# A change to a kernel

A Trainium2 kernel in raw Bass. Each change is traced through the code before it is run; then its result is given, and at the end why.

## The inputs

From the reference program:

~~~python
D_MODEL = 1024
BATCH = 1
SEQ = 256
DEPTH = 2
CHUNK = 64
D_MIX = D_MODEL
D_LRU = D_MIX // 2
LRU_BLOCKS = 8
LRU_BLOCK = D_LRU // LRU_BLOCKS
CONV_WIDTH = 4
LRU_C = 8.0
D_ATTN = D_MIX - D_LRU
HEAD_DIM = 64
N_Q_HEADS = D_ATTN // HEAD_DIM
N_KV_HEADS = 2
Q_PER_KV = N_Q_HEADS // N_KV_HEADS
D_KV = N_KV_HEADS * HEAD_DIM
WINDOW = 128
WINDOW_CHUNKS = WINDOW // CHUNK
BAND = WINDOW_CHUNKS * CHUNK
ROT_DIM = HEAD_DIM // 4
ROPE_THETA = 500000.0
MASK_VALUE = -1e30
OFF_GATE = D_LRU
OFF_Q = 2 * D_LRU
OFF_K = OFF_Q + D_ATTN
OFF_V = OFF_K + D_KV
D_IN = OFF_V + D_KV
D_FF = 2816
N_EXPERTS = 8
TOP_K = 2
D_FF_EXPERT = 2816
MOE_BLOCK = 256
N_DENSE = (DEPTH + 1) // 2
N_MOE = DEPTH // 2
DEEPNORM_ALPHA = (2 * DEPTH) ** 0.25
DEEPNORM_BETA = (8 * DEPTH) ** -0.25
LN_EPS = 1e-5
kernel_name = 'hybrid_rglru_swa_moe_deepnorm'
F32 = jnp.float32
~~~

The reference program's inputs, by name, type and shape:

~~~text
x: float32 [1, 256, 1024]
ln1_g: float32 [2, 1024]
ln1_b: float32 [2, 1024]
w_in: float32 [2, 1024, 1792]
conv_w: float32 [2, 4, 512]
conv_b: float32 [2, 512]
lru_wa: float32 [2, 8, 64, 64]
lru_ba: float32 [2, 512]
lru_wx: float32 [2, 8, 64, 64]
lru_bx: float32 [2, 512]
lru_lambda: float32 [2, 512]
attn_sink: float32 [2, 8]
w_out: float32 [2, 1024, 1024]
ln2_g: float32 [2, 1024]
ln2_b: float32 [2, 1024]
ffn_w_gate: float32 [1, 1024, 2816]
ffn_w_up: float32 [1, 1024, 2816]
ffn_w_down: float32 [1, 2816, 1024]
router_w: float32 [1, 1024, 8]
router_b: float32 [1, 8]
exp_w_gate: float32 [1, 8, 1024, 2816]
exp_w_up: float32 [1, 8, 1024, 2816]
exp_w_down: float32 [1, 8, 2816, 1024]
~~~

## The kernel

This version passes the check below. Parts that the changes do not touch are left out, as marked.

~~~python
from contextlib import ExitStack
import numpy as np
import concourse.bass as bass
from concourse import mybir
F32 = mybir.dt.float32
F32R = mybir.dt.float32r
I32 = mybir.dt.int32
U32 = mybir.dt.uint32
ALU = mybir.AluOpType
ACT = mybir.ActivationFunctionType
AX = mybir.AxisListType.X
P = 128
T = 256
NT = T // P
D = 1024
KT = D // P
DEPTH = 2
DLRU = 512
CT = DLRU // P
TAPS = 4
HD = 64
NH = 8
NKV = 2
CH = 64
ROT = 16
F = 2816
FC = 256
NCH = F // FC
NE = 8
ALPHA = float((2 * DEPTH) ** 0.25)
EPS = 1e-5
BIG = 1.0e6
PW = 2048
RING = 11
SPLIT = 3
HW = PW // 2
MIXP = 11
FFP = 3 * NCH
STREAM = 2 * MIXP + FFP
NPIECE = STREAM + NE * FFP
FFORDER = [("A", 0), ("B", 0)]
for _c in range(1, NCH):
    FFORDER += [("A", _c), ("B", _c), ("D", _c - 1)]
FFORDER += [("D", NCH - 1)]
STEP = {kc: i for i, kc in enumerate(FFORDER)}
H_AT = {STEP[("B", c)] + 1: c for c in range(NCH)}
T_AFTER = {(STEP[("A", 1)] if c == 0 else STEP[("D", c - 1)]): c for c in range(NCH - 1)}
HT_AT = {i + 1: c for i, c in T_AFTER.items()}
T_MID = STEP[("D", NCH - 2)]
SCAT_AFTER = {3: 0, 6: 1}
ACC_AT = {4: 0, 7: 1}
ST_AFTER = 8
ST_AT = 9
S_AT = 11
GATHER_AFTER = {14: 0, 17: 1}
XG_AT = FFP - 1
WARM = {"start": 8, "norm": 18, "rank": 10, "slots": 10}
POOL_PIECES = (MIXP + 1, MIXP + FFP + 1)
CHANW = TAPS * CT + 4 * CT
PARW = CHANW + 2 * NH
class Steps:
    def __init__(self, eng, sem):
        self.eng, self.sem, self.base, self.k = eng, sem, 0, 0
    def link(self, ins):
        self.mark(ins)
        self.settle()
    def mark(self, ins):
        self.k += 1
        ins.then_inc(self.sem, 1)
    def settle(self):
        self.eng.wait_ge(self.sem, self.base + self.k)
def build(nc, W, x_d, par_d, wbd_d, gb_d, cst_d, rt_d, out_d):
    with ExitStack() as ctx:
        def sb(name, shape, dt=F32):
            return ctx.enter_context(nc.sbuf_tensor(name, shape, dt))
        def sem(name):
            return ctx.enter_context(nc.semaphore(name))
# ... lines 78 to 85 left out
        ident = sb("ident", [P, P])
# ... lines 87 to 91 left out
        mv = sb("mv", [P, NT, 2])
        rstd = sb("rstd", [P, NT])
        njob_i = sb("njob_i", [P, 1], I32)
        junk = sb("junk", [P, 8])
        with nc.sbuf_tensor("scr", [P, 10384], F32) as scr:
# ... lines 97 to 99 left out
        S = sb("S", [P, NT, P], F32R)
        ST = sb("ST", [P, NT, P], F32R)
# ... lines 102 to 105 left out
        acc = sb("acc", [P, NT, D])
# ... lines 107 to 111 left out
        def region(first, n, pat=None, **kw):
            r = scr[:, first:first + n]
            return r.rearrange(pat, **kw) if pat else r
# ... lines 115 to 117 left out
        tmp = region(1024, 1024, pat="p (c t) -> p c t", c=CT)
        uc = region(2064, 1024, pat="p (c t) -> p c t", c=CT)
        ri = region(3088, 2048, pat="p (g c t) -> p g c t", g=2, c=CT)
# ... lines 121 to 125 left out
        gb = region(6160, 2048, pat="p (a n) -> p a n", a=2)
# ... lines 127 to 139 left out
        def small(first, n, pat=None, **kw):
            r = msc[:, first:first + n]
            return r.rearrange(pat, **kw) if pat else r
# ... lines 143 to 158 left out
        y32 = raw[:, RING - 1, 0:D]
        gbx = x[:, :, :]
        bank = ctx.enter_context(nc.psum_tensor("bank", [P, 8, 512], F32))
        raw_in = [sem(f"raw_in{s}") for s in range(RING)]
# ... lines 163 to 166 left out
        used = sem("piece_used")
        x_in = [sem(f"x_in{t}") for t in range(NT)]
        ident_in = sem("ident_in")
        cs_in = sem("cs_in")
        par_in = sem("par_in")
        wbd_in = sem("wbd_in")
        gb_in = sem("gb_in")
        rt_in = sem("rt_in")
        warm_rdy = sem("warm_rdy")
        x_rdy = sem("x_rdy")
        xT_ps = sem("xT_ps")
        xTh_rdy = sem("xTh_rdy")
        xTl_rdy = sem("xTl_rdy")
        u_sb = sem("u_sb")
        uc_rdy = sem("uc_rdy")
        qkv_sb = sem("qkv_sb")
        gate_ps = sem("gate_ps")
        sig_rdy = sem("sig_rdy")
        gelu_rdy = sem("gelu_rdy")
# ... lines 186 to 190 left out
        at_rdy = sem("at_rdy")
        v_rdy = sem("v_rdy")
        sq_rdy = sem("sq_rdy")
        ylru_rdy = sem("ylru_rdy")
        yh_rdy = sem("yh_rdy")
# ... lines 196 to 211 left out
        var_rdy = sem("var_rdy")
# ... lines 213 to 231 left out
        st_ps = sem("st_ps")
        st_sb = sem("st_sb")
        yl_sb = sem("yl_sb")
        sc_ps = sem("sc_ps")
        acc_rdy = sem("acc_rdy")
        dve_step = sem("dve_step")
        dve_tail = sem("dve_tail")
        yh_last = sem("yh_last")
        out_done = sem("out_done")
        block = ctx.enter_context(nc.Block())
        SB = (0, 1, 7, 6)
        LB = (7, 1, 0, 6)
        def xbank(t, g):
            return 6 * t + g
        @block.sync
        def _(sp):
            sp.dma_start(x[:, 0, :], x_d[0]).then_inc(x_in[0], 16)
            sp.dma_start(ident[:], cst_d[:, 0:P]).then_inc(ident_in, 16)
            sp.dma_start(raw[:, 0, 0:HW], W[0][:, 0:HW]).then_inc(first_in, 16)
            sp.dma_start(x[:, 1, :], x_d[1]).then_inc(x_in[1], 16)
            sp.dma_start(raw[:, 0, HW:PW], W[0][:, HW:PW]).then_inc(raw_in[0], 16)
            for s in range(1, RING):
                sp.dma_start(raw[:, s, :], W[s]).then_inc(raw_in[s], 16)
            rounds = NPIECE // RING
            with sp.Fori(1, rounds) as r:
                for s in range(RING):
                    sp.wait_ge(lo_rdy, r * (2 * RING) + 2 * (s + 1 - RING))
                    sp.dma_start(raw[:, s, :], W[bass.ds(r * RING + s, 1)].rearrange("a p n -> (a p) n")
                                 ).then_inc(raw_in[s], 16)
            sp.wait_ge(tab_rdy, 1)
            njob = sp.value_load(njob_i[0:1, 0:1], min_val=NE, max_val=2 * NE)
            with sp.If(njob > NE):
                with sp.Fori(rounds, njob * (FFP // RING) + STREAM // RING) as r:
                    for s in range(RING):
                        sp.wait_ge(lo_rdy, r * (2 * RING) + 2 * (s + 1 - RING))
                        sp.dma_start(raw[:, s, :],
                                     W[bass.ds(r * RING + (s - NE * FFP), 1)].rearrange("a p n -> (a p) n")
                                     ).then_inc(raw_in[s], 16)
            for s in range(2):
                sp.wait_ge(lo_rdy, njob * (2 * FFP) + 2 * (STREAM + s + 1 - RING))
                sp.dma_start(raw[:, s, :], W[STREAM + s]).then_inc(raw_in[s], 16)
            for t in range(NT):
                for n in range(2):
                    sp.wait_ge(x_rdy, 2 * ((2 * DEPTH - 1) * NT + t) + n + 1)
                    sp.dma_start(out_d[t][:, n * 512:(n + 1) * 512],
                                 acc[:, t, n * 512:(n + 1) * 512]).then_inc(out_done, 16)
            sp.wait_ge(out_done, 16 * 2 * NT)
        @block.gpsimd
        def _(pool):
            pool.dma_start(par[:], par_d).then_inc(par_in, 16)
            pool.dma_start(cs[:], cst_d[:, P:P + 64].rearrange("p (t a n) -> p t a n", t=NT, a=2)).then_inc(cs_in, 16)
            def low(p):
                for h in range(2):
                    pool.wait_ge(hi_rdy, 2 * p + h + 1)
                    nc.gpsimd.tensor_tensor(wlo[:, p % SPLIT, h * HW:(h + 1) * HW], raw[:, p % RING, h * HW:(h + 1) * HW],
                                            whi[:, p % SPLIT, h * HW:(h + 1) * HW].bitcast(F32),
                                            ALU.subtract).then_inc(pool_lo, 1)
            for l in range(DEPTH):
                if l:
                    pool.wait_ge(x_rdy, 4 * l * NT)
                pool.dma_start(scr[:, 0:1024], wbd_d[l]).then_inc(wbd_in, 16)
                if l == DEPTH - 1:
                    pool.wait_ge(ylru_rdy, 2 * DEPTH)
                    pool.dma_start(rtab[:], rt_d).then_inc(rt_in, 16)
                pool.wait_ge(pt_ps, 4 * (l + 1))
                pool.dma_start(gb.rearrange("p a n -> p (a n)"), gb_d[2 * l]).then_inc(gb_in, 16)
                if l == 0:
                    low(POOL_PIECES[0])
                pool.wait_ge(x_rdy, 2 * NT * (2 * l + 1))
                if l == 0:
                    pool.dma_start(gb.rearrange("p a n -> p (a n)"), gb_d[1]).then_inc(gb_in, 16)
                    low(POOL_PIECES[1])
                else:
                    pool.wait_ge(acc0_rdy, NT)
                    pool.dma_start(gbx.rearrange("p a n -> p (a n)"), gb_d[3]).then_inc(gb_in, 16)
        @block.tensor
        def _(pe):
            def piece(p, h=1):
                if p in POOL_PIECES:
                    pe.wait_ge(pool_lo, 2 * POOL_PIECES.index(p) + h + 1)
                else:
                    pe.wait_ge(lo_rdy, 2 * p + h + 1)
            def transpose_x(ph, t):
                for g in range(2):
                    if ph == 0:
                        pe.wait_ge(x_in[t], 16)
                        pe.wait_ge(ident_in, 16)
                    else:
                        pe.wait_ge(x_rdy, 2 * (NT * (ph - 1) + t) + g + 1)
                    for k in range(4):
                        last = nc.tensor.transpose(bank[:, xbank(t, g), k * P:(k + 1) * P],
                                                   x[:, t, (4 * g + k) * P:(4 * g + k + 1) * P], ident[:])
                    last.then_inc(xT_ps, 1)
            def keep_warm(n, b):
                for _ in range(n):
                    nc.tensor.matmul(bank[:, b, :], ah[:, 4 * T:4 * T + P], ah[:, 4 * T:4 * T + 512],
                                     start=True, stop=True)
            def split_ready(ph, t, g):
                pe.wait_ge(xTl_rdy, 4 * ph + 2 * t + g + 1)
            def three(out, sh, sl, mh, ml, first, last):
                nc.tensor.matmul(out, sh, mh, start=first, stop=False, skip_group_check=True)
                nc.tensor.matmul(out, sh, ml, start=False, stop=False, skip_group_check=True)
                return nc.tensor.matmul(out, sl, mh, start=False, stop=last, skip_group_check=True)
            def mixer(l):
                p0 = l * (MIXP + FFP)
                def wslot(p):
                    s = p % SPLIT
                    return (whi[:, s, :].rearrange("p (k n) -> p k n", k=KT),
                            wlo[:, s, :].rearrange("p (k n) -> p k n", k=KT))
                def channels(p, b):
                    piece(p)
                    wh, wl = wslot(p)
                    for c in range(2):
                        for k in range(KT):
                            last = three(bank[:, b, c * T:(c + 1) * T], wh[:, k, c * P:(c + 1) * P],
                                         wl[:, k, c * P:(c + 1) * P], xTh[:, k, :], xTl[:, k, :], k == 0, k == KT - 1)
                            if c and k % 4 == 3:
                                last.then_inc(used, 1)
                def rows(p, b, t, first=False):
                    wh, wl = wslot(p)
                    for k in range(KT):
                        if k % 4 == 0:
                            if first:
                                split_ready(2 * l, t, k // 4)
                            piece(p, k // 4)
                        last = three(bank[:, b, t * 256:(t + 1) * 256], xTh[:, k, t * P:(t + 1) * P],
                                     xTl[:, k, t * P:(t + 1) * P], wh[:, k, :], wl[:, k, :], k == 0, k == KT - 1)
                        if t == NT - 1 and k % 4 == 3:
                            last.then_inc(used, 1)
                def gates(cp):
                    pe.wait_ge(wbd_in, 16 * (l + 1))
                    pe.wait_ge(uc_rdy, CT * l + 2 * cp + 2)
                    for g in range(2):
                        b = cp if g == 0 else 7 - cp
                        for c in range(2):
                            last = nc.tensor.matmul(bank[:, b, c * T:(c + 1) * T], wbd[:, g, 2 * cp + c, :],
                                                    uc[:, 2 * cp + c, :], start=True, stop=True)
                        last.then_inc(gate_ps, 1)
# ... lines 370 to 383 left out
                def heads(j):
                    return lambda t, k: (xTh[:, 2 * j + k, t * P:(t + 1) * P], xTl[:, 2 * j + k, t * P:(t + 1) * P])
# ... lines 386 to 453 left out
            def down(p, act_t, first, last_piece, t):
                for k in range(2):
                    piece(p, k)
                    last = downmm(p % SPLIT, k, act_t(t, k), first and k == 0, last_piece and k == 1, t)
                    if t == NT - 1:
                        last.then_inc(used, 1)
                if last_piece and t == 0:
                    last.then_inc(y0_ps, 1)
# ... lines 462 to 475 left out
            def gate_up(slot, half, k, th, tl, t, b):
                wh = whi[:, slot, k * 512:(k + 1) * 512]
                wl = wlo[:, slot, k * 512:(k + 1) * 512]
                kk = 4 * half + k
                return three(bank[:, b, :], th[:, kk, t * P:(t + 1) * P], tl[:, kk, t * P:(t + 1) * P],
                             wh, wl, kk == 0, kk == KT - 1)
            def transpose_h(src, nt):
                for t in range(nt):
                    for k in range(2):
                        last = nc.tensor.transpose(bank[:, 6 + t, k * P:(k + 1) * P], src(t, k), ident[:])
                last.then_inc(hT_ps, 1)
            def dense():
                def gate_up_tile(i, half, t):
                    for k in range(4):
                        if k % 2 == 0:
                            piece(MIXP + i, k // 2)
                        last = gate_up((MIXP + i) % SPLIT, half, k, xTh, xTl, t, t)
                        if i == 1 and t == 0:
                            if k == 1:
                                transpose_x(1, 1)
                            if k == 3:
                                last.then_inc(gu0_ps, 1)
                        if t == NT - 1 and k % 2:
                            last.then_inc(used, 1)
                def turn_h(c):
                    pe.wait_ge(h_rdy, NT * (c + 1))
                    if c:
                        pe.wait_ge(hTl_rdy, c)
                    transpose_h(lambda t, k: hs[:, t, k * P:(k + 1) * P], NT)
# ... lines 505 to 529 left out
            def gather(b):
                for k in range(4):
                    kk = 4 * b + k
                    for n, (t, a) in enumerate(((0, xnh), (0, xnl), (1, xnh), (1, xnl))):
                        last = nc.tensor.matmul(bank[:, 4 + b, k * P:(k + 1) * P], a[:, t, kk * P:(kk + 1) * P],
                                                S[:, t, :], start=(n == 0), stop=(n == 3))
                last.then_inc(xg_ps, 1)
            def scatter(t, n, b):
                nc.tensor.matmul(bank[:, b, :], ST[:, t, :], yh[:, n * 512:(n + 1) * 512], start=True, stop=False)
                nc.tensor.matmul(bank[:, b, :], ST[:, t, :], yl[:, n * 512:(n + 1) * 512], start=False,
                                 stop=True).then_inc(sc_ps, 1)
            def router():
# ... lines 542 to 554 left out
                for t in range(NT):
                    pe.wait_ge(lgT_sb, t + 1)
                    nc.tensor.transpose(bank[:, 3, 3 * NE + 2 * t * NE:3 * NE + 2 * (t + 1) * NE],
                                        lgs[0:2 * NE, t * P:(t + 1) * P], ident[0:2 * NE, 0:2 * NE]).then_inc(lg_ps, 1)
                keep_warm(WARM["rank"], 4)
                pe.wait_ge(mk_rdy, 1)
# ... lines 561 to 579 left out
                def turn_h(c):
                    pe.wait_ge(h_rdy, j * NCH + (sb0 + c + 1))
                    pe.wait_ge(hTl_rdy, j * NCH + (hb + c))
                    transpose_h(lambda t, k: he[:, k * P:(k + 1) * P], 1)
# ... lines 584 to 629 left out
        def _(act):
            def hi_half(p, h):
                if p == 0 and h == 0:
                    act.wait_ge(first_in, 16)
                elif p == 0 or h == 0:
                    act.wait_ge(raw_in[p % RING], 16 * (p // RING + 1))
                if p >= SPLIT:
                    act.wait_ge(used, 2 * (p - SPLIT) + h + 1)
                nc.scalar.activation(whi[:, p % SPLIT, h * HW:(h + 1) * HW], raw[:, p % RING, h * HW:(h + 1) * HW],
                                     ACT.Copy).then_inc(hi_rdy, 1)
            def hi(p):
                for h in range(2):
                    hi_half(p, h)
            def split_x(ph, t):
                for g in range(2):
                    act.wait_ge(xT_ps, 4 * ph + 2 * t + g + 1)
                    nc.scalar.activation(xTh[:, 4 * g:4 * g + 4, t * P:(t + 1) * P],
                                         bank[:, xbank(t, g), :].rearrange("p (k t) -> p k t", k=4),
                                         ACT.Copy).then_inc(xTh_rdy, 1)
            def std(ph, split):
                nc.scalar.activation(junk[:, ph:ph + 1], ident[:, 0:1], ACT.Sqrt)
                for t in range(NT):
                    act.wait_ge(var_rdy, NT * ph + t + 1)
                    nc.scalar.activation(rstd[:, t:t + 1], mv[:, t, 1:2], ACT.Sqrt).then_inc(std_rdy, 1)
                    if split:
                        split_x(ph + 1, t)
                    if ph == 2:
                        act.wait_ge(x_rdy, 2 * (2 * NT + t + 1))
                        nc.scalar.activation(xnh[:, t, :], x[:, t, :], ACT.Copy).then_inc(xn_h, 1)
                        act.wait_ge(lgT_ps, t + 1)
                        nc.scalar.activation(lgs[0:2 * NE, t * P:(t + 1) * P], bank[0:2 * NE, 2, t * P:(t + 1) * P],
                                             ACT.Copy).then_inc(lgT_sb, 1)
            def mixer(l):
                p0 = l * (MIXP + FFP)
                if l == 0:
                    act.wait_ge(nsp_rdy, 1)
                    nc.scalar.activation(nsp[:, 2], nsp[:, 1], ACT.Exp, scale=-1.0).then_inc(nsp_e, 1)
# ... lines 667 to 669 left out
                    hi_half(0, 1)
                    hi(1)
                hi(p0 + 2)
                def rows_out(j, b, o):
                    act.wait_ge(used, 2 * (p0 + j + 1))
                    nc.scalar.activation(qkv[:, :, o * 256:(o + 1) * 256],
                                         bank[:, b, :].rearrange("p (t n) -> p t n", t=NT),
                                         ACT.Copy).then_inc(qkv_sb, 1)
                    hi(p0 + j + 3)
                def sigmoids(cp):
                    for g in range(2):
                        b = cp if g == 0 else 7 - cp
                        act.wait_ge(gate_ps, 4 * l + 2 * cp + g + 1)
                        for c in range(2):
                            o = TAPS * CT + (1 + g) * CT + 2 * cp + c
                            last = nc.scalar.activation(ri[:, g, 2 * cp + c, :], bank[:, b, c * T:(c + 1) * T],
                                                        ACT.Sigmoid, bias=par[:, l, o:o + 1])
                        last.then_inc(sig_rdy, 1)
                rows_out(0, 2, 0)
                for j in range(2):
                    act.wait_ge(used, 2 * (p0 + j + 2))
                    nc.scalar.activation(up[:, 2 * j:2 * j + 2, TAPS:TAPS + T],
                                         bank[:, j, :].rearrange("p (c t) -> p c t", c=2), ACT.Copy).then_inc(u_sb, 1)
                    hi(p0 + 4 + j)
                rows_out(3, 3, 1)
                sigmoids(0)
                rows_out(4, 4, 2)
                sigmoids(1)
                act.wait_ge(nsp_rdy, 2)
                act.wait_ge(sig_rdy, 4 * (l + 1))
                for c in range(CT):
                    nc.scalar.activation(avec[:, c, :], ri[:, 0, c, :], ACT.Exp, scale=nsp[:, 0, l, c:c + 1])
                for c in range(CT):
                    last = nc.scalar.activation(tmp[:, c, :], ri[:, 0, c, :], ACT.Tanh, scale=nsp[:, 1, l, c:c + 1])
                last.then_inc(at_rdy, 1)
                hi(p0 + 8)
                def gelu(j):
                    act.wait_ge(used, 2 * (p0 + 6 + j))
                    nc.scalar.activation(gel[:, 2 * j:2 * j + 2, :],
                                         bank[:, 5 + j, :].rearrange("p (c t) -> p c t", c=2),
                                         ACT.Gelu_apprx_tanh).then_inc(gelu_rdy, 1)
                act.wait_ge(v_rdy, l + 1)
                nc.scalar.activation(ri[:, 0], tmp[:], ACT.Sqrt).then_inc(sq_rdy, 1)
                for b in range(2):
                    act.wait_ge(qT_ps, 3 * l + b + 1)
                    nc.scalar.activation(qT[:, 2 * b:2 * b + 2, :], bank[:, 3 + b, :].rearrange("p (r t) -> p r t", r=2),
                                         ACT.Copy).then_inc(qT_sb, 1)
                act.wait_ge(qT_ps, 3 * l + 3)
                nc.scalar.activation(kT[:, :, CH:CH + T], bank[:, 2, :].rearrange("p (g t) -> p g t", g=NKV),
                                     ACT.Copy).then_inc(qT_sb, 1)
                gelu(0)
                act.wait_ge(used, 2 * (p0 + 7))
                for g in range(2):
                    act.wait_ge(ylru_rdy, 2 * l + g + 1)
                    nc.scalar.activation(xTh[:, 2 * g:2 * g + 2, :], tmp[:, 2 * g:2 * g + 2, :],
                                         ACT.Copy).then_inc(yh_rdy, 1)
                    if g == 0:
                        gelu(1)
                hi(p0 + 9)
                for b in range(4):
                    act.wait_ge(s_max, 5 * l + b + 1)
                    for r in range(4):
                        n = 4 * b + r
                        last = nc.scalar.activation(pr[:, b, r, :], bank[:, SB[b], r * P:(r + 1) * P], ACT.Exp,
                                                    bias=sm[:, 1, n:n + 1], scale=0.125, accum_out=sm[:, 2, n:n + 1])
                    last.then_inc(s_exp, 1)
                    if b == 0:
                        act.wait_ge(s_max, 5 * l + 5)
# ... lines 738 to 746 left out
                for j in range(3):
                    hi(p0 + 10 + j)
                if l == DEPTH - 1:
                    act.wait_ge(rt_in, 16)
                    nc.scalar.activation(rw2[:, :, 0, :], rw.rearrange("p (k e) -> p k e", k=KT),
# ... lines 752 to 754 left out
                def high_h(c):
                    act.wait_ge(hT_ps, c + 1)
                    nc.scalar.activation(hbuf[c % 2][0], bank[:, 6:8, 0:FC], ACT.Copy).then_inc(hTh_rdy, 1)
# ... lines 758 to 781 left out
            for t in range(NT):
                nc.scalar.activation(acc[:, t, :], x[:, t, :], ACT.Copy, scale=ALPHA).then_inc(acc0_rdy, 1)
            def split_rows(j):
                for b in range(2):
                    act.wait_ge(xg_ps, 2 * j + (b + 1))
                    nc.scalar.activation(xgh[:, 4 * b:4 * b + 4], bank[:, 4 + b, :].rearrange("p (k s) -> p k s", k=4),
                                         ACT.Copy).then_inc(xgh_rdy, 1)
# ... lines 789 to 793 left out
                def high_h(c):
                    act.wait_ge(hT_ps, j * NCH + (hb + c + 1))
                    nc.scalar.activation(hth[:, c % 2, :], bank[:, 6, 0:FC], ACT.Copy).then_inc(hTh_rdy, 1)
                def silu(c):
                    act.wait_ge(used, j * (2 * FFP) + 2 * (STREAM + STEP[("B", c)] + 1))
                    act.wait_ge(hT_ps, j * NCH + (hb + c))
                    nc.scalar.activation(he[:], bank[:, c % 2, 0:FC], ACT.Silu).then_inc(silu_rdy, 1)
# ... lines 801 to 831 left out
        def _(dve):
            chain = Steps(dve, dve_step)
            link = chain.link
            V = nc.vector
            def lo_half(p, h):
                after_pool = h == 0 and p - 1 in POOL_PIECES
                if after_pool:
                    dve.wait_ge(pool_lo, 2 * POOL_PIECES.index(p - 1) + 2)
                dve.wait_ge(hi_rdy, 2 * p + h + 1)
                V.tensor_tensor(wlo[:, p % SPLIT, h * HW:(h + 1) * HW], raw[:, p % RING, h * HW:(h + 1) * HW],
                                whi[:, p % SPLIT, h * HW:(h + 1) * HW].bitcast(F32),
                                ALU.subtract).then_inc(lo_rdy, 3 if after_pool else 1)
            def lo(p):
                for h in range(2):
                    lo_half(p, h)
            def split_x(ph, t):
                for g in range(2):
                    dve.wait_ge(xTh_rdy, 4 * ph + 2 * t + g + 1)
                    V.tensor_tensor(xTl[:, 4 * g:4 * g + 4, t * P:(t + 1) * P],
                                    bank[:, xbank(t, g), :].rearrange("p (k t) -> p k t", k=4),
                                    xTh[:, 4 * g:4 * g + 4, t * P:(t + 1) * P].bitcast(F32),
                                    ALU.subtract).then_inc(xTl_rdy, 1)
            def low_x(t):
                dve.wait_ge(xn_h, t + 1)
                V.tensor_tensor(xnl[:, t, :], x[:, t, :], xnh[:, t, :].bitcast(F32), ALU.subtract).then_inc(xn_l, 1)
            def norm(ph, last_piece):
                src, g2 = (acc, gbx) if ph == 3 else (x, gb)
                def residual(t):
                    if t == 0:
                        dve.wait_ge(y0_ps, ph + 1)
                    else:
                        dve.wait_ge(used, 2 * last_piece)
                    marks = []
                    for n in range(2):
                        sl = x[:, t, n * 512:(n + 1) * 512]
                        V.scalar_tensor_tensor(sl, sl, ALPHA, bank[:, 2 + 2 * t + n, :], ALU.mult,
                                               ALU.add).then_inc(chain.sem, 1)
                        chain.k += 1
                        marks.append(chain.base + chain.k)
                    return marks
                def stats(t, marks):
                    for n in range(2):
                        if marks:
                            dve.wait_ge(chain.sem, marks[n])
                        V.bn_stats(bnst[:, t, n, :], src[:, t, n * 512:(n + 1) * 512]).then_inc(chain.sem, 1)
                        chain.k += 1
                    dve.wait_ge(chain.sem, chain.base + chain.k)
                    link(V.bn_aggr(mv[:, t, :], bnst[:, t].rearrange("p a b -> p (a b)")))
                    V.tensor_scalar_add(mv[:, t, 1:2], mv[:, t, 1:2], EPS).then_inc(var_rdy, 1)
                def scale(t):
                    dve.wait_ge(gb_in, 16 * (ph + 1))
                    marks = []
                    for n in range(2):
                        sl = src[:, t, n * 512:(n + 1) * 512]
                        V.scalar_tensor_tensor(sl, sl, mv[:, t, 0:1], g2[:, 0, n * 512:(n + 1) * 512],
                                               ALU.subtract, ALU.mult).then_inc(chain.sem, 1)
                        chain.k += 1
                        marks.append(chain.base + chain.k)
                    dve.wait_ge(std_rdy, NT * ph + t + 1)
                    link(V.reciprocal(rstd[:, t:t + 1], rstd[:, t:t + 1]))
                    for n in range(2):
                        sl = src[:, t, n * 512:(n + 1) * 512]
                        dve.wait_ge(chain.sem, marks[n])
                        V.scalar_tensor_tensor(sl, sl, rstd[:, t:t + 1], g2[:, 1, n * 512:(n + 1) * 512],
                                               ALU.mult, ALU.add).then_inc(x_rdy, 1)
                if ph == 3:
                    return stats, scale
                stats(0, residual(0))
                scale(0)
                marks = residual(1)
                split_x(ph + 1, 0)
                stats(1, marks)
                scale(1)
                if ph == 2:
                    low_x(0)
                split_x(ph + 1, 1)
                if ph == 2:
                    low_x(1)
            def softplus():
                dve.wait_ge(par_in, 16)
                lam = par[:, :, TAPS * CT + 3 * CT:TAPS * CT + 4 * CT]
                link(V.tensor_scalar(nsp[:, 0], lam, -1.0, None, ALU.mult))
                V.tensor_tensor(nsp[:, 1], nsp[:, 0], lam, ALU.max).then_inc(nsp_rdy, 1)
            def softplus_series():
                dve.wait_ge(nsp_e, 1)
                y, s, s2, q = nsp[:, 2], nsp[:, 3], nsp[:, 4], nsp[:, 1]
                link(V.tensor_scalar(s2, y, 2.0, None, ALU.add))
                link(V.reciprocal(s2, s2))
                link(V.tensor_tensor(s, y, s2, ALU.mult))
                link(V.tensor_tensor(s2, s, s, ALU.mult))
# ... lines 922 to 929 left out
            def mixer(l):
# ... lines 931 to 937 left out
                chain.k += 3
                dve.wait_ge(dve_step, chain.base + chain.k)
                if l == 0:
                    softplus()
# ... lines 942 to 950 left out
                for j in range(2):
                    dve.wait_ge(u_sb, 2 * l + j + 1)
                    for tap in range(TAPS):
                        for c in (2 * j, 2 * j + 1):
                            w = pl[:, tap * CT + c:tap * CT + c + 1]
                            src = up[:, c, 1 + tap:1 + tap + T]
                            if tap == 0:
                                V.tensor_scalar(uc[:, c, :], src, w, pl[:, TAPS * CT + c:TAPS * CT + c + 1],
                                                ALU.mult, ALU.add).then_inc(chain.sem, 1)
                                chain.k += 1
                            else:
                                dve.wait_ge(chain.sem, chain.base + chain.k - 1)
                                ins = V.scalar_tensor_tensor(uc[:, c, :], src, w, uc[:, c, :], ALU.mult, ALU.add)
                                if tap == TAPS - 1:
                                    ins.then_inc(uc_rdy, 1)
                                    if c % 2 == 0:
                                        dve.wait_ge(chain.sem, chain.base + chain.k)
                                else:
                                    ins.then_inc(chain.sem, 1)
# ... lines 970 to 980 left out
                for t in range(NT):
                    link(V.tensor_tensor(heads[:, t, :, 0:8], ropa[:, t, :, 0:8], ropb[:, t, :, 8:16], ALU.subtract))
                    link(V.tensor_tensor(heads[:, t, :, 8:16], ropa[:, t, :, 8:16], ropb[:, t, :, 0:8], ALU.add))
                    for g in range(NKV):
                        src = qkv[:, t, 512 + g * HD:512 + (g + 1) * HD].unsqueeze(1).broadcast_to([P, 2, HD])
                        link(V.tensor_copy(kd[:, t, g, :].rearrange("p (a d) -> p a d", a=2), src))
                link(V.tensor_copy(vo[:], qkv[:, :, 640:768]))
                link(V.tensor_copy(ve[0:CH, :, :], qkv[0:CH, :, 640:768]))
                V.tensor_copy(ve[CH:P, 1, :], qkv[CH:P, 0, 640:768]).then_inc(rope_rdy, 1)
                lo(p0 + 7)
                dve.wait_ge(sig_rdy, 4 * (l + 1))
                link(V.tensor_tensor(ri[:, 1], ri[:, 1], uc[:], ALU.mult))
                dve.wait_ge(at_rdy, l + 1)
                link(V.tensor_tensor(ri[:, 0], avec[:], avec[:], ALU.mult))
                V.scalar_tensor_tensor(tmp.rearrange("p c t -> p (c t)"), ri[:, 0].rearrange("p c t -> p (c t)"), 1.0,
                                       tmp.rearrange("p c t -> p (c t)"), ALU.add, ALU.mult).then_inc(v_rdy, 1)
                lo(p0 + 8)
                def low_y(g):
                    dve.wait_ge(yh_rdy, 4 * l + g + 1)
                    V.tensor_tensor(xTl[:, 2 * g:2 * g + 2, :], tmp[:, 2 * g:2 * g + 2, :],
                                    xTh[:, 2 * g:2 * g + 2, :].bitcast(F32), ALU.subtract).then_inc(yl_rdy, 1)
                dve.wait_ge(sq_rdy, l + 1)
                link(V.tensor_tensor(ri[:, 1], ri[:, 1], ri[:, 0], ALU.mult))
                for g in range(2):
                    for c in (2 * g, 2 * g + 1):
                        V.tensor_tensor_scan(tmp[:, c, :], avec[:, c, :], ri[:, 1, c, :], 0.0, ALU.mult,
                                             ALU.add).then_inc(chain.sem, 1)
                        chain.k += 1
                    if g:
                        low_y(0)
                    dve.wait_ge(chain.sem, chain.base + chain.k)
                    dve.wait_ge(gelu_rdy, 2 * l + g + 1)
                    V.tensor_tensor(tmp[:, 2 * g:2 * g + 2, :], tmp[:, 2 * g:2 * g + 2, :], gel[:, 2 * g:2 * g + 2, :],
                                    ALU.mult).then_inc(ylru_rdy, 1)
                sink = pl[:, CHANW:CHANW + 16]
                for b in range(4):
                    if b == 1:
                        low_y(1)
                    sc = bank[:, SB[b], :].rearrange("p (r k) -> p r k", r=4)
                    dve.wait_ge(s_ps, 4 * l + b + 1)
                    if b < 2:
                        link(V.memset(sc[0:CH, :, CH:P], -8.0e30))
                    m = sm[:, 0, 4 * b:4 * b + 4]
                    link(V.tensor_reduce(m, sc, AX, ALU.max))
                    link(V.scalar_tensor_tensor(m, m, 0.125, sink[:, 4 * b:4 * b + 4], ALU.mult, ALU.max))
                    V.tensor_scalar(sm[:, 1, 4 * b:4 * b + 4], m, -1.0, None, ALU.mult).then_inc(s_max, 1)
                V.tensor_tensor(sm[:, 3, :], sink, sm[:, 0, :], ALU.subtract).then_inc(s_max, 1)
                lo(p0 + 9)
                dve.wait_ge(es_rdy, l + 1)
                for b in range(4):
                    dve.wait_ge(s_exp, 4 * l + b + 1)
                    d = sm[:, 2, 4 * b:4 * b + 4]
                    link(V.tensor_tensor(d, d, sm[:, 3, 4 * b:4 * b + 4], ALU.add))
                    link(V.reciprocal(d, d))
                    V.tensor_tensor(pr[:, b], pr[:, b], d.unsqueeze(2).broadcast_to([P, 4, P]),
                                    ALU.mult).then_inc(p_rdy, 1)
                if l == DEPTH - 1:
                    V.memset(ST[:].bitcast(F32), 0.0).then_inc(st_sb, 1)
                    chain.mark(V.memset(wt[:], 0.0))
                    link(V.memset(ps_[:], 4 * BIG))
                for g in range(2):
                    dve.wait_ge(yh_rdy, 4 * l + 3 + g)
                    V.tensor_tensor(xTl[:, 4 + 2 * g:6 + 2 * g, :], bank[:, g, :].rearrange("p (r t) -> p r t", r=2),
                                    xTh[:, 4 + 2 * g:6 + 2 * g, :].bitcast(F32), ALU.subtract).then_inc(yl_rdy, 1)
                for j in range(2):
                    lo(p0 + 10 + j)
                if l == DEPTH - 1:
                    dve.wait_ge(rw_h, 1)
                    V.tensor_tensor(rw2[:, :, 1, :], rw.rearrange("p (k e) -> p k e", k=KT),
                                    rw2[:, :, 0, :].bitcast(F32), ALU.subtract).then_inc(rw_l, 1)
                norm(2 * l, p0 + MIXP)
            def dense():
                def low_h(c):
                    dve.wait_ge(hTh_rdy, c + 1)
                    hh, hl = hbuf[c % 2]
                    V.tensor_tensor(hl, bank[:, 6:8, 0:FC], hh.bitcast(F32), ALU.subtract).then_inc(hTl_rdy, 1)
                for i in range(FFP):
                    tiles = [0] if i == 0 else [] if i not in H_AT else range(0 if H_AT[i] else 1, NT)
# ... lines 1059 to 1082 left out
            chain.settle()
            V.tensor_tensor(tw[:, 0, :], mx8[:, :, 1], mx8[:, :, 0], ALU.subtract).then_inc(tw_in, 1)
            link(V.tensor_copy(ixf[:], ix8[:].bitcast(U32)))
            for a in range(2):
                for t in range(NT):
                    chain.mark(V.tensor_scalar(oh[:, a, t, :], iota[:, 0:NE], ixf[:, t, a:a + 1], None, ALU.is_equal))
            chain.settle()
            V.tensor_tensor(mk[:], oh[:, 0], oh[:, 1], ALU.add).then_inc(mk_rdy, 1)
            dve.wait_ge(mk_rdy, 1)
            link(V.tensor_scalar(far[:], mk[:], -BIG, BIG, ALU.mult, ALU.add))
# ... lines 1093 to 1110 left out
            def one_hot(j):
                link(V.tensor_copy(pc.unsqueeze(2), ps_[:, :, bass.ds(j, 1)]))
                for t in range(NT):
                    ins = V.tensor_scalar(S[:, t, :], iota, pc[:, t:t + 1], None, ALU.is_equal)
                ins.then_inc(S_rdy, 1)
            def split_rows(j):
                for b in range(2):
                    dve.wait_ge(xgh_rdy, 2 * j + (b + 1))
                    V.tensor_tensor(xgl[:, 4 * b:4 * b + 4], bank[:, 4 + b, :].rearrange("p (k s) -> p k s", k=4),
                                    xgh[:, 4 * b:4 * b + 4].bitcast(F32), ALU.subtract).then_inc(xgl_rdy, 1)
            def add_up(count, t, n, b):
                dve.wait_ge(sc_ps, count)
                sl = acc[:, t, n * 512:(n + 1) * 512]
                V.scalar_tensor_tensor(sl, bank[:, b, :], wc[:, t:t + 1], sl, ALU.mult, ALU.add).then_inc(acc_rdy, 1)
            one_hot(0)
            tables()
# ... lines 1127 to 1133 left out
            LINKS = 2
            with dve.Fori(0, njob) as j:
                chain.base, chain.k = j * LINKS + c0, 0
                def make_h(c):
                    dve.wait_ge(silu_rdy, j * NCH + (sb0 + c + 1))
                    V.tensor_tensor(he[:], he[:], bank[:, c % 2, FC:2 * FC], ALU.mult).then_inc(h_rdy, 1)
                def low_h(c):
                    dve.wait_ge(hTh_rdy, j * NCH + (hb + c + 1))
                    V.tensor_tensor(htl[:, c % 2, :], bank[:, 6, 0:FC], hth[:, c % 2, :].bitcast(F32),
                                    ALU.subtract).then_inc(hTl_rdy, 1)
                for i in range(FFP):
                    if i == 0:
                        dve.wait_ge(yh_sb, j + 1)
                        V.tensor_tensor(yl[:], bank[:, 2:4, :].rearrange("p b n -> p (b n)"), yh[:].bitcast(F32),
                                        ALU.subtract).then_inc(yl_sb, 1)
                    if i == 3:
                        link(V.tensor_copy(wc.unsqueeze(2), wt[:, :, bass.ds(j, 1)]))
                    if i in H_AT and H_AT[i]:
                        make_h(H_AT[i])
                    if i in HT_AT:
# ... lines 1154 to 1160 left out
                    for h in range(2):
                        dve.wait_ge(hi_rdy, j * (2 * FFP) + (2 * q + h + 1))
                        V.tensor_tensor(wlo[:, q % SPLIT, h * HW:(h + 1) * HW], raw[:, q % RING, h * HW:(h + 1) * HW],
                                        whi[:, q % SPLIT, h * HW:(h + 1) * HW].bitcast(F32),
                                        ALU.subtract).then_inc(lo_rdy, 1)
                        if i == T_MID and h == 0:
                            low_h(NCH - 1)
                        if i == 1 and h == 0:
                            make_h(0)
                    if i in ACC_AT:
                        t = ACC_AT[i]
                        add_up(j * 4 + (2 * t + 1), t, 0, 4)
                        add_up(j * 4 + (2 * t + 2), t, 1, 5)
                assert chain.k == LINKS
            chain.sem, chain.base, chain.k = dve_tail, 0, 0
            link(V.tensor_copy(wc.unsqueeze(2), wt[:, :, bass.ds(njob, 1)]))
            stats, scale = norm(3, None)
            for t in range(NT):
                for n in range(2):
                    add_up(njob * 4 + (2 * t + n + 1), t, n, LB[2 * t + n])
                dve.wait_ge(acc_rdy, njob * 4 + 2 * (t + 1))
                link(V.memset(rstd[:, t:t + 1], 0.0))
                stats(t, None)
                scale(t)
def pack_weights(v):
    W = np.empty((NPIECE, P, PW), np.float32)
    at = 0
    def ff(wg, wu, wd, at):
        g = wg.reshape(2, 4, P, NCH, FC)
        u = wu.reshape(2, 4, P, NCH, FC)
        d = wd.reshape(NCH, 2, P, D)
        for i, (kind, c) in enumerate(FFORDER):
            if kind == "D":
                W[at + i] = d[c].transpose(1, 0, 2).reshape(P, PW)
            else:
                h = "AB".index(kind)
                dst = W[at + i].reshape(P, 4, 2, FC)
                dst[:, :, 0] = g[h, :, :, c].transpose(1, 0, 2)
                dst[:, :, 1] = u[h, :, :, c].transpose(1, 0, 2)
# ... lines 1200 to 1216 left out
def kernel(**inputs):
# ... lines 1218 to 1220 left out
    W = pack_weights(v)
# ... lines 1222 to 1235 left out
    gb = np.empty((2 * DEPTH, P, 2, D), np.float32)
# ... lines 1237 to 1257 left out
    aps = [nc.dram_tensor(k, a.shape, F32, kind="ExternalInput").ap() for k, a in arrays.items()]
    out = nc.dram_tensor("out_d", (NT, P, D), F32, kind="ExternalOutput").ap()
# ... lines 1260 to 1263 left out
~~~

## The check

Each version is built for the chip and then run in the instruction-level simulator with its race detector on. The run must end, and the outputs must be finite and agree with the reference within bounds. A version can fail by a data race, a semaphore race, a deadlock, NaN or inf, wrong values, a read of memory that it has not written, or a refusal by the build. The simulator fills memory that was never written with NaN and refuses most reads of bytes that still belong to an earlier tile.

## Change 1, to the kernel above

~~~diff
--- before.py
+++ after.py
@@ -48,7 +48,7 @@
 HT_AT = {i + 1: c for i, c in T_AFTER.items()}
 T_MID = STEP[("D", NCH - 2)]
 SCAT_AFTER = {3: 0, 6: 1}
-ACC_AT = {4: 0, 7: 1}
+ACC_AT = {4: (0, 0), 5: (0, 1), 7: (1, 0), 8: (1, 1)}
 ST_AFTER = 8
 ST_AT = 9
 S_AT = 11
@@ -173,7 +173,10 @@
         gb_in = sem("gb_in")
         rt_in = sem("rt_in")
         warm_rdy = sem("warm_rdy")
-        x_rdy = sem("x_rdy")
+        xa_rdy = sem("xa_rdy")
+        xb_rdy = sem("xb_rdy")
+        rs_rdy = sem("rs_rdy")
+        pool_step = sem("pool_step")
         xT_ps = sem("xT_ps")
         xTh_rdy = sem("xTh_rdy")
         xTl_rdy = sem("xTl_rdy")
@@ -238,6 +241,14 @@
         dve_tail = sem("dve_tail")
         yh_last = sem("yh_last")
         out_done = sem("out_done")
+        def wait_x(eng, ph, t, n):
+            if (t, n) == (0, 1):
+                eng.wait_ge(xb_rdy, ph + 1)
+            else:
+                eng.wait_ge(xa_rdy, 3 * ph + {(0, 0): 1, (1, 0): 2, (1, 1): 3}[t, n])
+        def wait_all_x(eng, ph):
+            eng.wait_ge(xa_rdy, 3 * (ph + 1))
+            eng.wait_ge(xb_rdy, ph + 1)
         block = ctx.enter_context(nc.Block())
         SB = (0, 1, 7, 6)
         LB = (7, 1, 0, 6)
@@ -272,7 +283,7 @@
                 sp.dma_start(raw[:, s, :], W[STREAM + s]).then_inc(raw_in[s], 16)
             for t in range(NT):
                 for n in range(2):
-                    sp.wait_ge(x_rdy, 2 * ((2 * DEPTH - 1) * NT + t) + n + 1)
+                    wait_x(sp, 2 * DEPTH - 1, t, n)
                     sp.dma_start(out_d[t][:, n * 512:(n + 1) * 512],
                                  acc[:, t, n * 512:(n + 1) * 512]).then_inc(out_done, 16)
             sp.wait_ge(out_done, 16 * 2 * NT)
@@ -280,6 +291,15 @@
         def _(pool):
             pool.dma_start(par[:], par_d).then_inc(par_in, 16)
             pool.dma_start(cs[:], cst_d[:, P:P + 64].rearrange("p (t a n) -> p t a n", t=NT, a=2)).then_inc(cs_in, 16)
+            steps = Steps(pool, pool_step)
+            def norm(ph):
+                src, g2 = (acc, gbx) if ph == 3 else (x, gb)
+                pool.wait_ge(rs_rdy, NT * ph + 1)
+                pool.wait_ge(gb_in, 16 * (ph + 1))
+                sl = src[:, 0, 512:D]
+                steps.link(nc.gpsimd.tensor_scalar(sl, sl, mv[:, 0, 0:1], rstd[:, 0:1], ALU.subtract, ALU.mult))
+                steps.link(nc.gpsimd.tensor_tensor(sl, sl, g2[:, 0, 512:D], ALU.mult))
+                nc.gpsimd.tensor_tensor(sl, sl, g2[:, 1, 512:D], ALU.add).then_inc(xb_rdy, 1)
             def low(p):
                 for h in range(2):
                     pool.wait_ge(hi_rdy, 2 * p + h + 1)
@@ -288,7 +308,7 @@
                                             ALU.subtract).then_inc(pool_lo, 1)
             for l in range(DEPTH):
                 if l:
-                    pool.wait_ge(x_rdy, 4 * l * NT)
+                    wait_all_x(pool, 2 * l - 1)
                 pool.dma_start(scr[:, 0:1024], wbd_d[l]).then_inc(wbd_in, 16)
                 if l == DEPTH - 1:
                     pool.wait_ge(ylru_rdy, 2 * DEPTH)
@@ -297,13 +317,15 @@
                 pool.dma_start(gb.rearrange("p a n -> p (a n)"), gb_d[2 * l]).then_inc(gb_in, 16)
                 if l == 0:
                     low(POOL_PIECES[0])
-                pool.wait_ge(x_rdy, 2 * NT * (2 * l + 1))
+                norm(2 * l)
+                wait_all_x(pool, 2 * l)
                 if l == 0:
                     pool.dma_start(gb.rearrange("p a n -> p (a n)"), gb_d[1]).then_inc(gb_in, 16)
                     low(POOL_PIECES[1])
                 else:
                     pool.wait_ge(acc0_rdy, NT)
                     pool.dma_start(gbx.rearrange("p a n -> p (a n)"), gb_d[3]).then_inc(gb_in, 16)
+                norm(2 * l + 1)
         @block.tensor
         def _(pe):
             def piece(p, h=1):
@@ -317,7 +339,7 @@
                         pe.wait_ge(x_in[t], 16)
                         pe.wait_ge(ident_in, 16)
                     else:
-                        pe.wait_ge(x_rdy, 2 * (NT * (ph - 1) + t) + g + 1)
+                        wait_x(pe, ph - 1, t, g)
                     for k in range(4):
                         last = nc.tensor.transpose(bank[:, xbank(t, g), k * P:(k + 1) * P],
                                                    x[:, t, (4 * g + k) * P:(4 * g + k + 1) * P], ident[:])
@@ -654,7 +676,8 @@
                     if split:
                         split_x(ph + 1, t)
                     if ph == 2:
-                        act.wait_ge(x_rdy, 2 * (2 * NT + t + 1))
+                        for n in range(2):
+                            wait_x(act, 2, t, n)
                         nc.scalar.activation(xnh[:, t, :], x[:, t, :], ACT.Copy).then_inc(xn_h, 1)
                         act.wait_ge(lgT_ps, t + 1)
                         nc.scalar.activation(lgs[0:2 * NE, t * P:(t + 1) * P], bank[0:2 * NE, 2, t * P:(t + 1) * P],
@@ -702,14 +725,12 @@
                 for c in range(CT):
                     last = nc.scalar.activation(tmp[:, c, :], ri[:, 0, c, :], ACT.Tanh, scale=nsp[:, 1, l, c:c + 1])
                 last.then_inc(at_rdy, 1)
-                hi(p0 + 8)
+                nc.scalar.activation(junk[:, 6 + l:7 + l], ident[:, 0:1], ACT.Sqrt)
                 def gelu(j):
                     act.wait_ge(used, 2 * (p0 + 6 + j))
                     nc.scalar.activation(gel[:, 2 * j:2 * j + 2, :],
                                          bank[:, 5 + j, :].rearrange("p (c t) -> p c t", c=2),
                                          ACT.Gelu_apprx_tanh).then_inc(gelu_rdy, 1)
-                act.wait_ge(v_rdy, l + 1)
-                nc.scalar.activation(ri[:, 0], tmp[:], ACT.Sqrt).then_inc(sq_rdy, 1)
                 for b in range(2):
                     act.wait_ge(qT_ps, 3 * l + b + 1)
                     nc.scalar.activation(qT[:, 2 * b:2 * b + 2, :], bank[:, 3 + b, :].rearrange("p (r t) -> p r t", r=2),
@@ -717,6 +738,8 @@
                 act.wait_ge(qT_ps, 3 * l + 3)
                 nc.scalar.activation(kT[:, :, CH:CH + T], bank[:, 2, :].rearrange("p (g t) -> p g t", g=NKV),
                                      ACT.Copy).then_inc(qT_sb, 1)
+                act.wait_ge(v_rdy, l + 1)
+                nc.scalar.activation(ri[:, 0], tmp[:], ACT.Sqrt).then_inc(sq_rdy, 1)
                 gelu(0)
                 act.wait_ge(used, 2 * (p0 + 7))
                 for g in range(2):
@@ -725,6 +748,7 @@
                                          ACT.Copy).then_inc(yh_rdy, 1)
                     if g == 0:
                         gelu(1)
+                hi(p0 + 8)
                 hi(p0 + 9)
                 for b in range(4):
                     act.wait_ge(s_max, 5 * l + b + 1)
@@ -861,6 +885,8 @@
                         dve.wait_ge(y0_ps, ph + 1)
                     else:
                         dve.wait_ge(used, 2 * last_piece)
+                    if ph and t == 0:
+                        dve.wait_ge(xb_rdy, ph)
                     marks = []
                     for n in range(2):
                         sl = x[:, t, n * 512:(n + 1) * 512]
@@ -879,21 +905,20 @@
                     link(V.bn_aggr(mv[:, t, :], bnst[:, t].rearrange("p a b -> p (a b)")))
                     V.tensor_scalar_add(mv[:, t, 1:2], mv[:, t, 1:2], EPS).then_inc(var_rdy, 1)
                 def scale(t):
+                    halves = range(1 if t == 0 else 2)
                     dve.wait_ge(gb_in, 16 * (ph + 1))
-                    marks = []
-                    for n in range(2):
+                    for n in halves:
                         sl = src[:, t, n * 512:(n + 1) * 512]
-                        V.scalar_tensor_tensor(sl, sl, mv[:, t, 0:1], g2[:, 0, n * 512:(n + 1) * 512],
-                                               ALU.subtract, ALU.mult).then_inc(chain.sem, 1)
-                        chain.k += 1
-                        marks.append(chain.base + chain.k)
+                        chain.mark(V.scalar_tensor_tensor(sl, sl, mv[:, t, 0:1], g2[:, 0, n * 512:(n + 1) * 512],
+                                                          ALU.subtract, ALU.mult))
                     dve.wait_ge(std_rdy, NT * ph + t + 1)
-                    link(V.reciprocal(rstd[:, t:t + 1], rstd[:, t:t + 1]))
-                    for n in range(2):
+                    V.reciprocal(rstd[:, t:t + 1], rstd[:, t:t + 1]).then_inc(rs_rdy, 1)
+                    chain.settle()
+                    dve.wait_ge(rs_rdy, NT * ph + t + 1)
+                    for n in halves:
                         sl = src[:, t, n * 512:(n + 1) * 512]
-                        dve.wait_ge(chain.sem, marks[n])
                         V.scalar_tensor_tensor(sl, sl, rstd[:, t:t + 1], g2[:, 1, n * 512:(n + 1) * 512],
-                                               ALU.mult, ALU.add).then_inc(x_rdy, 1)
+                                               ALU.mult, ALU.add).then_inc(xa_rdy, 1)
                 if ph == 3:
                     return stats, scale
                 stats(0, residual(0))
@@ -994,7 +1019,6 @@
                 link(V.tensor_tensor(ri[:, 0], avec[:], avec[:], ALU.mult))
                 V.scalar_tensor_tensor(tmp.rearrange("p c t -> p (c t)"), ri[:, 0].rearrange("p c t -> p (c t)"), 1.0,
                                        tmp.rearrange("p c t -> p (c t)"), ALU.add, ALU.mult).then_inc(v_rdy, 1)
-                lo(p0 + 8)
                 def low_y(g):
                     dve.wait_ge(yh_rdy, 4 * l + g + 1)
                     V.tensor_tensor(xTl[:, 2 * g:2 * g + 2, :], tmp[:, 2 * g:2 * g + 2, :],
@@ -1016,6 +1040,7 @@
                 for b in range(4):
                     if b == 1:
                         low_y(1)
+                        lo(p0 + 8)
                     sc = bank[:, SB[b], :].rearrange("p (r k) -> p r k", r=4)
                     dve.wait_ge(s_ps, 4 * l + b + 1)
                     if b < 2:
@@ -1168,9 +1193,8 @@
                         if i == 1 and h == 0:
                             make_h(0)
                     if i in ACC_AT:
-                        t = ACC_AT[i]
-                        add_up(j * 4 + (2 * t + 1), t, 0, 4)
-                        add_up(j * 4 + (2 * t + 2), t, 1, 5)
+                        t, n = ACC_AT[i]
+                        add_up(j * 4 + (2 * t + n + 1), t, n, 4 + n)
                 assert chain.k == LINKS
             chain.sem, chain.base, chain.k = dve_tail, 0, 0
             link(V.tensor_copy(wc.unsqueeze(2), wt[:, :, bass.ds(njob, 1)]))
~~~

### Trace

1. Hunks in order.
 - `ACC_AT` splits each pair of accumulator adds over two steps (banks 4, 5, `acc`).
 - `x_rdy` becomes `xa_rdy` (DVE) and `xb_rdy` (Pool); `rs_rdy` and `pool_step` are new, with helpers `wait_x` and `wait_all_x`.
 - The SP, Pool, PE and ACT waits are renamed.
 - Pool gains `norm(ph)` on `src[:, 0, 512:D]`, reading `mv[:, 0, 0:1]`, `rstd[:, 0:1]` and `g2`.
 - ACT gains a dummy Sqrt into `junk[:, 6+l]`. The real Sqrt moves behind the qT/kT copies, and `hi(p0 + 8)` behind `gelu(1)`.
 - DVE gains an `xb_rdy` wait in `residual(0)`, a new `scale`, and moves `lo(p0 + 8)` to `b == 1`.

2. Counts. `scale(0)` has `halves = range(1)`, so one `xa_rdy`; `scale(1)` gives two, 3 per phase. Phase 0: (0,0)=1, (1,0)=2, (1,1)=3. Phase 3: 10, 11, 12. The map `3 * ph + {1,2,3}` agrees. `xb_rdy` rises once per Pool norm: 1..4. `rs_rdy` rises twice per phase; Pool waits `NT * ph + 1` = 1, 3, 5, 7, each the t=0 reciprocal. Each of these semaphores has a single incrementing engine.

3. Does Pool read finished data? DVE waited for both residual marks, both `bn_stats` and `bn_aggr` before `var_rdy`, ACT's Sqrt follows that, and the reciprocal follows `std_rdy`. `rs_rdy` is attached to the reciprocal itself, so mean, rstd and x are complete. DVE touches columns 0:512 and Pool 512:1024: disjoint. Inside Pool, both intermediate steps use `steps.link`, a real wait with a running k (2, 4, 6, 8); the third instruction carries `xb_rdy`.

4. Can mv[:,0], rstd[:,0] or x[:,0] be rewritten while Pool still reads? Phases 1 and 2: `if ph and t == 0: dve.wait_ge(xb_rdy, ph)` precedes the residual, stats and hence ACT's next Sqrt. Phase 3 has no residual. There the chain is ACT `wait_x(act, 2, 0, 1)` → `xnh` → `xn_h` → DVE `low_x(0)`, earlier in DVE's stream than the tail's `memset(rstd)` and `stats`. Ordered. In the tail, DVE goes on with acc[:,1], mv[:,1], rstd[:,1], which Pool does not touch.

5. Is `gb` overwritten too early? Pool issues gb_d[1] after `wait_all_x(pool, 0)`: xa 3 and its own xb 1. DVE's first-stage reads of `g2[:,0]` were settled by `chain.settle()` before the second stage. gb_d[2] is issued after phase 1 is complete via `wait_all_x(pool, 1)`. gb_d[3] into `gbx`, i.e. x, needs xa 9, xb 3 and `acc0_rdy`, as strong as the former waits. `norm(3)` then waits `gb_in` 64. Fine.

6. DVE's `scale`: the reciprocal left the chain, but `dve.wait_ge(rs_rdy, NT * ph + t + 1)` covers its result and `chain.settle()` covers the halves. With `chain.sem = dve_tail`, `mark` and `settle` use `self.sem`, hence the tail semaphore. The loop's `c0` comes from a left-out line; the chain total before it shrinks, which matters only if that line holds a literal. Loop links stay 2 (`one_hot` and `wc`).

7. Pool queue deadlock? PE's transpose of (0,1) now needs Pool, and DVE's `split_x(ph+1, 0)` needs that. Phase 0: Pool stands in `low(12)` first; `hi(12)` is the last of `hi(p0 + 10 + j)` and needs piece 9 used, all before the norm. Phase 1: Pool stands in `low(45)` before `norm(1)`. `hi(45)` needs piece 42 used, which is dense step 31. If ACT issued `hi(45)` only after `std(1)`, a cycle would close. ACT's dense loop is left out. Mixer 0 ends at hi(12), mixer 1 starts with `hi(p0 + 2)` = 46, so the 33 dense steps supply 13..45, the last at step 32. That is naturally ahead of `std(1)`. The printed lines show no cycle.

8. Phase 2: Pool waits `pt_ps` 8, loads gb_d[2], then does norm(2); no `low` lies between. Phase 3: only `wait_all_x(pool, 2)`, `acc0_rdy` and the DMA precede. Neither blocks.

9. Moved Sqrt. ACT now waits `qT_ps` before `v_rdy`. The transposes rest on q/k after rope, and DVE gives `rope_rdy` before `v_rdy` and never needs `sq_rdy` for it. Could PE need `ylru` or `yl` before qT? Those already required `gelu(0)`, behind the qT copies. The Sqrt still waits `v_rdy` and precedes `gelu(0)`, and DVE's scan waits `sq_rdy`. No cycle.

10. Moved piece 8. `hi(p0+8)` waits piece 5 used; `gelu(0)` has its own wait `used >= 2*(p0+6)`, so the removed wait leaves no gap. Does PE want piece 8 before the first scores? Its stationary operands are xTh/xTl tiles 2 and 3, whose low parts come from `low_y(1)`, already placed after `s_ps` for b=0. `lo(p0 + 8)` follows `low_y(1)` directly and before the wait for `s_ps` b=1. So a PE that waits for its `yl` meets lo(8) at once. ACT's hi(8) precedes its first `s_max` wait and comes behind `gelu(1)` and the `yh` copies, with its own waits on `raw_in` and piece 5 used. Order 7, 8, 9 of `hi_rdy`/`lo_rdy` is kept, so counts and SP's ring waits hold.

11. Dummy Sqrt: `junk` has 8 columns, so 6 and 7 are in bounds; `std` uses 0..3. `ident` is visible to ACT through `xT_ps`, whose PE side waited `ident_in`. It waits for nothing.

12. `ACC_AT`. Scatter 0 after step 3 fills banks 4, 5; adds at i=4 (count 4j+1) and i=5 (4j+2). Scatter 1 after step 6; adds at i=7 (4j+3), i=8 (4j+4). The `acc_rdy` sequence is unchanged. PE's guard on banks 4, 5 is left out; a PE piece is lowered about two DVE steps ahead, so step 6's piece was never behind the i=4 adds, and an explicit `acc_rdy` guard is what the layout calls for. Does delay deadlock? DVE i=5 needs hTh of chunk 1 (turned after step 4) and weights freed by about step 4; i=8 needs the turn after step 7 and weights freed by about step 7, neither beyond a scatter that waits for count 4j+2. ST work at 9 and gather at 14 remain later. `wc` is rewritten at i=3 of the next trip, or after the loop behind the last trip.

13. Operand legality: Pool's operands are all SBUF fp32, with two fp32 [P,1] scalars, and no PSUM. The arithmetic is `(x-m)*r*g+b` rather than `(x-m)*g*r+b`: a rounding difference.

14. Weighing: no printed line gives a race or a cycle. The riskiest new access is Pool's in-place pass over `x[:, 0, 512:D]` with shared `mv`/`rstd`, closed by `dve.wait_ge(xb_rdy, ph)` and, for phase 3, the `xn_h` chain. Remaining risk sits in left-out lines: ACT's place for hi(45), PE's waits around piece 8 and banks 4/5, and `c0`. The forecast is a pass.

Verdict before the run: it passes the check (chance of passing: 83 in 100).

### Result

The version passed the check.

## Why change 1 passed

A near version was refused by the build:

~~~text
ValueError: I-353: Engine Pool is invalid for TensorScalarPtr instruction. Must be DVE. A scalar_tensor_tensor runs only on the Vector engine (DVE), and the compiler refuses the program. Use nc.vector.scalar_tensor_tensor
  line 1276, in kernel: build(nc, *aps, out)
  line 282, in build: @block.gpsimd
  line 316, in _: norm(2 * l)
  line 293, in norm: steps.link(nc.gpsimd.scalar_tensor_tensor(sl, sl, mv[:, t, 0:1], g2[:, 0, 512:D],
~~~

From that version to this one (the hunks that bear on the fault; 8 others are left out):

~~~diff
--- before.py
+++ after.py
@@ -287,13 +295,10 @@
             def norm(ph):
                 src, g2 = (acc, gbx) if ph == 3 else (x, gb)
-                for t in range(NT):
-                    pool.wait_ge(var_rdy, NT * ph + t + 1)
-                    pool.wait_ge(gb_in, 16 * (ph + 1))
-                    sl = src[:, t, 512:D]
-                    steps.link(nc.gpsimd.scalar_tensor_tensor(sl, sl, mv[:, t, 0:1], g2[:, 0, 512:D],
-                                                              ALU.subtract, ALU.mult))
-                    pool.wait_ge(rs_rdy, NT * ph + t + 1)
-                    nc.gpsimd.scalar_tensor_tensor(sl, sl, rstd[:, t:t + 1], g2[:, 1, 512:D],
-                                                   ALU.mult, ALU.add).then_inc(xb_rdy, 1)
+                pool.wait_ge(rs_rdy, NT * ph + 1)
+                pool.wait_ge(gb_in, 16 * (ph + 1))
+                sl = src[:, 0, 512:D]
+                steps.link(nc.gpsimd.tensor_scalar(sl, sl, mv[:, 0, 0:1], rstd[:, 0:1], ALU.subtract, ALU.mult))
+                steps.link(nc.gpsimd.tensor_tensor(sl, sl, g2[:, 0, 512:D], ALU.mult))
+                nc.gpsimd.tensor_tensor(sl, sl, g2[:, 1, 512:D], ALU.add).then_inc(xb_rdy, 1)
             def low(p):
                 for h in range(2):
~~~

The case could most easily have broken where Pool takes over half of tile 0's normalisation. The near version issued `nc.gpsimd.scalar_tensor_tensor(sl, sl, mv[:, t, 0:1], g2[:, 0, 512:D], ...)`, and the build refused it: "Engine Pool is invalid for TensorScalarPtr instruction. Must be DVE." The deciding rule comes from that message: a `scalar_tensor_tensor` runs only on the Vector engine.

This version's Pool `norm` uses three instructions of other forms: `tensor_scalar(sl, sl, mv[:, 0, 0:1], rstd[:, 0:1], ALU.subtract, ALU.mult)`, then `tensor_tensor` with `g2[:, 0, 512:D]` and `tensor_tensor` with `g2[:, 1, 512:D]`. All operands are SBUF, so the Trainium skill's ban on PSUM for GpSimd is respected too. `scalar_tensor_tensor` stays on DVE.

The order also holds. `pool.wait_ge(rs_rdy, NT * ph + 1)` waits on the t = 0 reciprocal, which follows statistics and Sqrt. `steps.link` separates the in-place Pool steps, and the last one raises `xb_rdy`. Before the next residual of tile 0, `dve.wait_ge(xb_rdy, ph)` protects `x`, `mv` and `rstd` in phases 1 and 2. For phase 3, `wait_x(act, 2, 0, 1)`, `xn_h` and `low_x(0)` protect `mv` and `rstd` before DVE rewrites them. No chip run is shown.

The trace in hindsight. The forecast was right. Steps 3 and 4 decided the ordering. One clause of step 12 is false as worded: the turn after step 7, which DVE i=8 needs, lies behind the scatter after step 6. That does no harm if the scatter waits for count 4j+2, since the i=5 add already supplies it. Step 13 checked memory, dtype and scalar shape, but never asked which instruction forms Pool accepts, the point on which the near version was refused. Step 6 left `c0` open, step 7 guessed ACT's dense order for piece 45, step 10 inferred the tiles piece 8 needs, and step 12 guessed PE's guard on banks 4 and 5 and how far DVE runs ahead. The pass settles these for the simulator: no deadlock, race or miscount was reported. It does not show which left-out line closes each.

To carry over. When elementwise work moves from Vector to Pool, check the instruction form as well as the operands: the build refuses `scalar_tensor_tensor` there, while this `tensor_scalar` and `tensor_tensor` sequence is accepted. Then follow each shared scalar to its next overwrite.
